# A change to a kernel

A Trainium2 kernel in Tile. Each change is traced through the code before it is run; then its result is given, and at the end why.

## The inputs

From the reference program:

~~~python
D_MODEL = 1024
BATCH = 1
SEQ = 256
DEPTH = 2
HEAD_DIM = 64
D_MIX = D_MODEL
GROUP_W = D_MIX // 4
N_HEADS_A = GROUP_W // HEAD_DIM
N_HEADS_B = GROUP_W // HEAD_DIM
N_GROUPS_C = 4
N_GROUPS_D = 4
MOBA_BLOCK = 256
MOBA_TOPK = 3
QBLOCK = 128
ROPE_THETA = 500000.0
ROPE_DIM = HEAD_DIM // 4
SGU_CHUNK = 128
POOL_WINDOWS = (2, 4, 8, 16)
D_FF = 2816
CONV_WIDTH = 3
DN_ALPHA = (2 * DEPTH) ** 0.25
DN_BETA = (8 * DEPTH) ** -0.25
LN_EPS = 1e-5
IN_SIZES = (GROUP_W, GROUP_W, GROUP_W, GROUP_W, GROUP_W, GROUP_W, N_HEADS_B, GROUP_W, GROUP_W, GROUP_W)
IN_SPLITS = tuple(int(s) for s in np.cumsum(IN_SIZES)[:-1])
N_IN = int(sum(IN_SIZES))
kernel_name = "hybrid_moba_fox_sgu_pool_block"
_drawn_inputs = setup_inputs
def setup_inputs(seed: int = 0) -> dict:
    key = jax.random.key(seed)
    ks = jax.random.split(key, 20)
    L = DEPTH
    nrm = jax.random.normal
    f32 = jnp.float32
    ch = GROUP_W // N_GROUPS_D
    return {
        'x': nrm(ks[0], (BATCH, SEQ, D_MODEL), f32),
        'w_in': nrm(ks[1], (L, D_MODEL, N_IN), f32) * D_MODEL ** -0.5,
        'b_forget': 3.0 + 0.1 * nrm(ks[2], (L, N_HEADS_B), f32),
        'sgu_ln_g': 1.0 + 0.05 * nrm(ks[3], (L, GROUP_W), f32),
        'sgu_ln_b': 0.02 * nrm(ks[4], (L, GROUP_W), f32),
        'sgu_w': nrm(ks[5], (L, N_GROUPS_C, SGU_CHUNK, SGU_CHUNK), f32) * SGU_CHUNK ** -0.5,
        'sgu_b': 1.0 + 0.1 * nrm(ks[6], (L, N_GROUPS_C, SGU_CHUNK), f32),
        'pool_w': nrm(ks[7], (L, N_GROUPS_D, ch, ch), f32) * ch ** -0.5,
        'pool_scale': 1.0 + 0.1 * nrm(ks[8], (L, GROUP_W), f32),
        'w_o': nrm(ks[9], (L, D_MIX, D_MODEL), f32) * D_MIX ** -0.5 * DN_BETA,
        'ln1_g': 1.0 + 0.05 * nrm(ks[10], (L, D_MODEL), f32),
        'ln1_b': 0.02 * nrm(ks[11], (L, D_MODEL), f32),
        'w_up': nrm(ks[12], (L, D_MODEL, 2 * D_FF), f32) * D_MODEL ** -0.5,
        'conv_w': nrm(ks[13], (L, CONV_WIDTH, 2 * D_FF), f32) * CONV_WIDTH ** -0.5,
        'conv_b': 0.02 * nrm(ks[14], (L, 2 * D_FF), f32),
        'w_down': nrm(ks[15], (L, D_FF, D_MODEL), f32) * D_FF ** -0.5 * DN_BETA,
        'ln2_g': 1.0 + 0.05 * nrm(ks[16], (L, D_MODEL), f32),
        'ln2_b': 0.02 * nrm(ks[17], (L, D_MODEL), f32),
    }
def setup_inputs(seed=0):
    import zlib
    import numpy as np
    out = dict(_drawn_inputs(seed))
    spreads = {}
    factors = {'b_forget': 64.0,
     'sgu_ln_g': 8.0,
     'sgu_ln_b': 33.377,
     'sgu_b': 3.328,
     'pool_scale': 2.709,
     'conv_b': 6.606}
    for name, (base, spread) in spreads.items():
        noise = np.random.default_rng([zlib.crc32(name.encode()), seed]).standard_normal(out[name].shape)
        drawn = base * np.exp(spread * noise) if base else spread * noise
        out[name] = __import__('jax').numpy.asarray(drawn.astype(out[name].dtype))
    for name, factor in factors.items():
        out[name] = (out[name] * factor).astype(out[name].dtype)
    return out
~~~

## The kernel

This version passes the check below.

~~~python
import math
from contextlib import ExitStack
import concourse.bass as bass
import concourse.tile as tile
from concourse import mybir
from concourse._compat import with_exitstack
F32 = mybir.dt.float32
F32R = mybir.dt.float32r
AF = mybir.ActivationFunctionType
ALU = mybir.AluOpType
AX = mybir.AxisListType
P = 128
S = 256
DM = 1024
DEPTH = 2
NKT = DM // P
DFF = 2816
NPAIR = DFF // P
HD = 64
ALPHA = (2 * DEPTH) ** 0.25
LN_EPS = 1e-5
MASK = -(2.0**100)
RAWS = 5
UNITS = 9
AHEAD = 4
NTOK = 3
NSKEW_DN = 6
WU = 1040
W2 = 7
YB = 8
O_ORDER = (4, 5, 2, 3, 6, 7, 0, 1)
DOWN_AFTER = {j: (j - 1,) for j in range(6, NPAIR)}
DOWN_AFTER.update({3: (0,), 4: (1, 2), 5: (3, 4), NPAIR: (NPAIR - 1,)})
CW_COS, CW_SIN, CW_ID, CW_TRI, CW_MASK, CW_INV = 0, 512, 1024, 1152, 1408, 1536
CW = 2048
@with_exitstack
def hybrid_block(ctx, tc, x, xT, wA1, wA2, wA3, wZ, wO, wU, wD, lnp, vecs, sguwT, colp, convp, poolw, consts, out):
    nc = tc.nc
    ctx.enter_context(nc.allow_low_precision("float32r parts of an exact split"))
    cpool = ctx.enter_context(tc.tile_pool(name="cpool", bufs=1))
    wpool = ctx.enter_context(tc.tile_pool(name="wpool", bufs=2))
    apool = ctx.enter_context(tc.tile_pool(name="apool", bufs=2))
    ppool = ctx.enter_context(tc.tile_pool(name="ppool", bufs=8, space=bass.MemoryType.PSUM))
    def psum():
        return ppool.tile([P, 512], F32, tag="ps", name="ps")
    cst = cpool.tile([P, CW], F32, name="cst")
    cos2 = cst[:, CW_COS:CW_COS + 512]
    sin2 = cst[:, CW_SIN:CW_SIN + 512]
    ident = cst[:, CW_ID:CW_ID + P]
    tri = cst[:, CW_TRI:CW_TRI + 256]
    inv = cst[:, CW_INV:CW_INV + 512].rearrange("p (g t) -> p g t", g=2)
    ident_r = cpool.tile([P, P], F32R, name="ident_r")
    mask_r = cpool.tile([P, P], F32R, name="mask_r")
    tri_r = cpool.tile([P, 256], F32R, name="tri_r")
    neghalf = cpool.tile([P, 4], F32, name="neghalf")
    stream = []
    index = {}
    def plan(key, src, width):
        index[key] = len(stream)
        stream.append((src, width))
    for l in range(DEPTH):
        for i in range(4):
            plan((l, "A1", i), wA1[l, i], 1024)
        for i in range(2):
            plan((l, "A2", i), wA2[l, i], 1040)
        for i in range(2):
            plan((l, "A3", i), wA3[l, i], 1024)
        for i in range(10):
            plan((l, "Z", i), wZ[l, i], 1024)
        for i, kt in enumerate(O_ORDER):
            plan((l, "O", kt), wO[l, kt], 1024)
        for j in range(NPAIR + 4):
            if j < NPAIR:
                for c in range(2):
                    plan((l, "U", j, c), wU[l, j, c], 1024)
            for kt in DOWN_AFTER.get(j, ()):
                plan((l, "D", kt), wD[l, kt], 1024)
    units = {}
    loaded = {}
    done = {"dma": 0, "split": 0}
    def load_one(pieces=1):
        i = done["dma"]
        src, width = stream[i]
        raw = wpool.tile([P, WU], F32, tag="raw", name="raw", bufs=RAWS)
        n = width // pieces
        for p in range(pieces):
            nc.sync.dma_start(raw[:, p * n:(p + 1) * n], src[:, p * n:(p + 1) * n])
        loaded[i] = raw
        done["dma"] += 1
    def split_one(pieces=1):
        i = done["split"]
        width = stream[i][1]
        while done["dma"] <= i:
            load_one(pieces)
        raw = loaded.pop(i)
        h = wpool.tile([P, WU], F32R, tag="wh", name="wh", bufs=UNITS)
        lo = wpool.tile([P, WU], F32R, tag="wl", name="wl", bufs=UNITS)
        n = width // pieces
        for p in range(pieces):
            ps = slice(p * n, (p + 1) * n)
            nc.scalar.copy(h[:, ps], raw[:, ps])
            nc.vector.tensor_sub(lo[:, ps], raw[:, ps], h[:, ps].bitcast(F32))
        units[i] = (h, lo)
        done["split"] += 1
        while done["dma"] < min(done["split"] + RAWS, len(stream)):
            load_one()
    def weights(key, ahead=AHEAD):
        i = index[key]
        while done["split"] <= min(i + ahead, len(stream) - 1):
            split_one()
        return units[i]
    xTh = cpool.tile([P, NKT, S], F32R, name="xTh")
    xTl = cpool.tile([P, NKT, S], F32R, name="xTl")
    x_sb = [None, None]
    def load_x():
        for m in range(2):
            x_sb[m] = apool.tile([P, DM], F32, tag=f"x{m}", name=f"x{m}", bufs=1)
            nc.sync.dma_start(x_sb[m], x[m * P:(m + 1) * P, :])
    for g, kn in enumerate((1, 1, 2, 4)):
        k0 = (0, 1, 2, 4)[g]
        ks = slice(k0, k0 + kn)
        xt = wpool.tile([P, WU], F32, tag="raw", name="xt", bufs=RAWS)
        xv = xt[:, :kn * S].rearrange("p (k t) -> p k t", k=kn)
        nc.sync.dma_start(xv, xT[:, ks, :])
        if g == 0:
            load_one(2)
        nc.scalar.copy(xTh[:, ks, :], xv)
        nc.vector.tensor_sub(xTl[:, ks, :], xv, xTh[:, ks, :].bitcast(F32))
        if g == 1:
            split_one(2)
        elif g > 1:
            split_one()
    nc.gpsimd.memset(neghalf, -0.5)
    nc.sync.dma_start(cst, consts)
    weights((0, "A1", 3), 0)
    nc.vector.tensor_copy(ident_r, ident)
    nc.vector.tensor_copy(mask_r, cst[:, CW_MASK:CW_MASK + P])
    nc.vector.tensor_copy(tri_r, tri)
    def bcast_rows(src, n):
        return bass.AP(tensor=src.tensor, offset=src.offset, ap=[[0, P], [1, n]])
    lay = {}
    def load_layer(l):
        d = {}
        d["vec"] = apool.tile([P, 516], F32, tag="vec", name="vec", bufs=1)
        nc.sync.dma_start(d["vec"], bcast_rows(vecs[l], 516))
        d["col"] = apool.tile([P, 6], F32, tag="col", name="col")
        nc.sync.dma_start(d["col"], colp[l])
        d["sw"] = apool.tile([P, 4, P], F32, tag="sw", name="sw", bufs=1)
        nc.sync.dma_start(d["sw"], sguwT[l])
        nc.gpsimd.affine_select(out=d["sw"], in_=d["sw"], pattern=[[0, 4], [1, P]], compare_op=ALU.is_ge,
                                fill=0.0, base=0, channel_multiplier=-1)
        d["pw"] = apool.tile([P, 2, P], F32, tag="pw", name="pw", bufs=1)
        nc.sync.dma_start(d["pw"], poolw[l])
        lay[l] = d
    def load_conv(l):
        cv = apool.tile([P, 4, 2 * NPAIR], F32, tag="conv", name="conv", bufs=1)
        nc.sync.dma_start(cv, convp[l])
        lay[l]["conv"] = cv
    def load_ln(l, which):
        t = apool.tile([P, 2, DM], F32, tag="lnp", name="lnp", bufs=1)
        row = lnp[l, which]
        nc.sync.dma_start(t, bass.AP(tensor=row.tensor, offset=row.offset, ap=[[0, P], [DM, 2], [1, DM]]))
        return t
    def layer_norm(m, acc, ln, final):
        r = apool.tile([P, DM], F32, tag="r", name="r", bufs=1)
        st = apool.tile([P, 2, 6], F32, tag="lnst", name="lnst")
        for n in range(2):
            ns = slice(512 * n, 512 * n + 512)
            nc.vector.scalar_tensor_tensor(r[:, ns], x_sb[m][:, ns], ALPHA, acc[n], op0=ALU.mult, op1=ALU.add)
            nc.vector.bn_stats(st[:, n, :], r[:, ns])
        mv = apool.tile([P, 4], F32, tag="mv", name="mv")
        nc.vector.bn_aggr(mv[:, 0:2], st.rearrange("p a b -> p (a b)"))
        nc.gpsimd.tensor_scalar(mv[:, 2:3], mv[:, 1:2], LN_EPS, None, op0=ALU.add)
        nc.gpsimd.tensor_tensor(mv[:, 3:4], mv[:, 2:3], neghalf[:, 0:1], op=ALU.pow)
        xn = apool.tile([P, DM], F32, tag=f"x{m}", name=f"x{m}", bufs=1)
        for n in range(2):
            ns = slice(512 * n, 512 * n + 512)
            nc.vector.scalar_tensor_tensor(r[:, ns], r[:, ns], mv[:, 0:1], ln[:, 0, ns],
                                           op0=ALU.subtract, op1=ALU.mult)
        for n in range(2):
            ns = slice(512 * n, 512 * n + 512)
            nc.vector.scalar_tensor_tensor(xn[:, ns], r[:, ns], mv[:, 3:4], ln[:, 1, ns],
                                           op0=ALU.mult, op1=ALU.add)
            if final:
                nc.sync.dma_start(out[m * P:(m + 1) * P, ns], xn[:, ns])
        x_sb[m] = xn
        def turn(n):
            tp = psum()
            for k in range(4):
                nc.tensor.transpose(tp[:, k * P:(k + 1) * P], xn[:, 512 * n + k * P:512 * n + (k + 1) * P], ident)
            tv = tp.rearrange("p (k t) -> p k t", k=4)
            ks, ms = slice(4 * n, 4 * n + 4), slice(m * P, (m + 1) * P)
            nc.scalar.copy(xTh[:, ks, ms], tv)
            nc.vector.tensor_sub(xTl[:, ks, ms], tv, xTh[:, ks, ms].bitcast(F32))
        return turn
    def y_transposed(ysb, yh, yl):
        tp = psum()
        for m in range(2):
            nc.tensor.transpose(tp[:, m * P:(m + 1) * P], ysb[:, m, :], ident)
        nc.scalar.copy(yh, tp[:, :S])
        nc.vector.tensor_sub(yl, tp[:, :S], yh.bitcast(F32))
    def mixer(l, norm2):
        d = lay[l]
        vec = d["vec"]
        yT = {}
        for kt in range(NKT):
            yh = apool.tile([P, S], F32R, tag="yh", name="yh", bufs=YB)
            yl = apool.tile([P, S], F32R, tag="yl", name="yl", bufs=YB)
            yT[kt] = (yh, yl)
        V, U, VN = [], [], []
        zf = apool.tile([P, 2, 4], F32, tag="zf", name="zf")
        tok = {}
        def tokens(key, m):
            wd, nk = {"A1": (512, 2), "A2": (260, 4), "A3": (256, 4)}[key]
            ms = slice(m * P, (m + 1) * P)
            acc = psum()
            for k in range(NKT):
                h, lo = weights((l, key, k // nk))
                o = (k % nk) * wd
                wh, wl = h[:, o:o + wd], lo[:, o:o + wd]
                a = acc[:, :wd]
                nc.tensor.matmul(a, xTh[:, k, ms], wh, start=(k == 0), stop=False)
                nc.tensor.matmul(a, xTh[:, k, ms], wl, start=False, stop=False)
                nc.tensor.matmul(a, xTl[:, k, ms], wh, start=False, stop=(k == NKT - 1))
            if key == "A1":
                v = apool.tile([P, 512], F32, tag=f"v{m}", name="v", bufs=1)
                nc.scalar.copy(v, acc)
                V.append(v)
            elif key == "A2":
                u = apool.tile([P, S], F32, tag="u", name="u")
                nc.scalar.activation(u, acc[:, :256], AF.Gelu)
                nc.vector.tensor_add(zf[:, m, :], acc[:, 256:260], vec[:, 512:516])
                U.append(u)
            else:
                gv = apool.tile([P, 4, HD], F32, tag="gv", name="gv")
                nc.scalar.activation(gv.rearrange("p g c -> p (g c)"), acc[:, :256], AF.Gelu)
                st = apool.tile([P, 4, 6], F32, tag="sst", name="sst")
                mv = apool.tile([P, 4, 2], F32, tag="smv", name="smv")
                rs = apool.tile([P, 2, 4], F32, tag="srs", name="srs")
                for g in range(4):
                    nc.vector.bn_stats(st[:, g, :], gv[:, g, :])
                for g in range(4):
                    nc.vector.bn_aggr(mv[:, g, :], st[:, g, :])
                nc.gpsimd.tensor_scalar(rs[:, 0, :], mv[:, :, 1], LN_EPS, None, op0=ALU.add)
                nc.gpsimd.tensor_tensor(rs[:, 1, :], rs[:, 0, :], neghalf, op=ALU.pow)
                for g in range(4):
                    nc.vector.tensor_scalar(gv[:, g, :], gv[:, g, :], mv[:, g, 0:1], rs[:, 1, g:g + 1],
                                            op0=ALU.subtract, op1=ALU.mult)
                gf = gv.rearrange("p g c -> p (g c)")
                nc.gpsimd.tensor_mul(gf, gf, vec[:, 0:256])
                nc.gpsimd.tensor_add(gf, gf, vec[:, 256:512])
                VN.append(gv)
        order = (("A1", 0), ("A1", 1), ("A2", 0), ("A2", 1), ("A3", 0), ("A3", 1))
        if norm2 is not None:
            order = (("A1", 0), ("A2", 0), ("A1", 1), ("A2", 1), ("A3", 0), ("A3", 1))
        for i, (key, m) in enumerate(order):
            tokens(key, m)
            if i == 0 and norm2 is not None:
                turn1 = norm2()
            if i == 1 and norm2 is not None:
                turn1(0)
                turn1(1)
        if norm2 is None:
            load_x()
        zz = zf.rearrange("p m h -> p (m h)")
        nz = apool.tile([P, 8], F32, tag="nz", name="nz")
        w = apool.tile([P, 8], F32, tag="w", name="w")
        t1 = apool.tile([P, 8], F32, tag="t1", name="t1")
        s1 = apool.tile([P, 8], F32, tag="s1", name="s1")
        s2 = apool.tile([P, 8], F32, tag="s2", name="s2")
        pl = apool.tile([P, 8], F32, tag="pl", name="pl")
        nlog = apool.tile([P, 2, 4], F32, tag="nlog", name="nlog")
        nlf = nlog.rearrange("p m h -> p (m h)")
        nh = apool.tile([P, 2, 4], F32R, tag="nh", name="nh")
        nl = apool.tile([P, 2, 4], F32R, tag="nl", name="nl")
        cq = apool.tile([P, 2, 4], F32, tag="cq", name="cq")
        def forget_gates():
            nc.vector.scalar_tensor_tensor(nz, zz, -1.0, zz, op0=ALU.mult, op1=ALU.min)
            nc.scalar.activation(w, nz, AF.Exp)
            nc.vector.tensor_scalar(t1, w, 2.0, None, op0=ALU.add)
            nc.vector.reciprocal(t1, t1)
            nc.vector.tensor_mul(s1, w, t1)
            nc.vector.tensor_mul(s2, s1, s1)
            nc.vector.tensor_scalar(pl, s2, 1.0 / 15, None, op0=ALU.mult)
            for c in (13, 11, 9, 7, 5, 3):
                nc.vector.scalar_tensor_tensor(pl, pl, 1.0 / c, s2, op0=ALU.add, op1=ALU.mult)
            nc.vector.scalar_tensor_tensor(pl, pl, 1.0, s1, op0=ALU.add, op1=ALU.mult)
            nc.vector.tensor_scalar(t1, zz, 0.0, None, op0=ALU.min)
            nc.vector.scalar_tensor_tensor(nlf, pl, 2.0, t1, op0=ALU.mult, op1=ALU.subtract)
            nc.vector.tensor_copy(nh, nlog)
            nc.vector.tensor_sub(nl, nlog, nh.bitcast(F32))
        def cumulate():
            cps = psum()
            nc.tensor.matmul(cps[:, 0:4], tri[:, 0:P], nlog[:, 0, :], start=True, stop=True)
            nc.tensor.matmul(cps[:, 4:8], tri[:, P:2 * P], nlog[:, 0, :], start=True, stop=False)
            nc.tensor.matmul(cps[:, 4:8], tri[:, 0:P], nlog[:, 1, :], start=False, stop=True)
            nc.vector.tensor_scalar(cq.rearrange("p m h -> p (m h)"), cps[:, 0:8], -1.0, None, op0=ALU.mult)
        yc = [apool.tile([P, 2, P], F32, tag="yc", name="yc") for _ in range(2)]
        def gating():
            for m in range(2):
                ps = psum()
                for g in range(4):
                    gs = slice(g * HD, (g + 1) * HD)
                    nc.tensor.matmul(ps[:, gs], d["sw"][:, g, :], VN[m][:, g, :], start=True, stop=True)
                for g in range(4):
                    gs = slice(g * HD, (g + 1) * HD)
                    nc.vector.scalar_tensor_tensor(yc[g // 2][:, m, (g % 2) * HD:(g % 2 + 1) * HD], ps[:, gs],
                                                   d["col"][:, g:g + 1], U[m][:, gs], op0=ALU.add, op1=ALU.mult)
        def gating_out():
            for kt in range(2):
                y_transposed(yc[kt], *yT[4 + kt])
        zacc = {}
        def feature(i, c):
            if c == 0:
                zacc[i] = psum()
            h, lo = weights((l, "Z", 2 * i + c))
            a = zacc[i][:, c * S:(c + 1) * S]
            for k in range(NKT):
                wh, wl = h[:, k * P:(k + 1) * P], lo[:, k * P:(k + 1) * P]
                nc.tensor.matmul(a, wh, xTh[:, k, :], start=(k == 0), stop=False)
                nc.tensor.matmul(a, wh, xTl[:, k, :], start=False, stop=False)
                nc.tensor.matmul(a, wl, xTh[:, k, :], start=False, stop=(k == NKT - 1))
        att = {}
        def rotary(i, z_i):
            acc = zacc[z_i]
            z = apool.tile([P, 512], F32, tag="w2", name="zrot", bufs=W2)
            nc.scalar.copy(z, acc)
            sw = apool.tile([P, 512], F32, tag="w2", name="swp", bufs=W2)
            nc.vector.stream_shuffle(sw, z, [(q + 8) % 16 if q < 16 else q for q in range(32)])
            nc.gpsimd.tensor_mul(sw, sw, sin2)
            qk = apool.tile([P, 2, S], F32, tag="w2", name="qk", bufs=W2)
            qf = qk.rearrange("p a t -> p (a t)")
            nc.vector.tensor_mul(qf, acc, cos2)
            nc.vector.tensor_add(qf, qf, sw)
            att[0, i] = {"qk": qk}
        def forget(i, z_i):
            acc = zacc[z_i]
            qk = apool.tile([P, 2, S], F32, tag="w2", name="qk", bufs=W2)
            nc.scalar.mul(qk[:, 0, :], acc[:, :S], HD ** -0.5)
            nc.scalar.copy(qk[:, 1, :], acc[:, S:])
            att[1, i] = {"qk": qk}
        def scores(mx, i):
            t = att[mx, i]
            qk = t["qk"]
            nm = apool.tile([P, 2, 2], F32, tag="nm", name="nm")
            sm = t["sm"] = apool.tile([P, 2, 2], F32, tag="sm", name="sm")
            sc = []
            for hh in range(2):
                rows = slice(hh * HD, (hh + 1) * HD)
                ps = psum()
                sc.append(ps)
                for m in range(2):
                    o, n = (0, P) if m == 0 else (P, 2 * P)
                    a, dg = ps[:, o:o + n], ps[:, o + n - P:o + n]
                    nc.tensor.matmul(a, qk[rows, 0, m * P:(m + 1) * P], qk[rows, 1, 0:n], start=True, stop=False)
                    if mx == 1:
                        for part in (nh, nl):
                            hd = 2 * i + hh
                            nc.tensor.matmul(a, part[:, 0, hd:hd + 1].to_broadcast([P, P]), tri_r[:, 0:n],
                                             start=False, stop=False)
                            if m == 1:
                                nc.tensor.matmul(dg, part[:, 1, hd:hd + 1].to_broadcast([P, P]), tri_r[:, 0:P],
                                                 start=False, stop=False)
                    nc.tensor.matmul(dg, ident_r, mask_r, start=False, stop=True)
                for m in range(2):
                    o, n = (0, P) if m == 0 else (P, 2 * P)
                    nc.vector.reduce_max(nm[:, m, hh:hh + 1], ps[:, o:o + n], axis=AX.X, negate=True)
            if mx == 1:
                cqv = cq[:, :, 2 * i:2 * i + 2]
                nm2 = apool.tile([P, 2, 2], F32, tag="nm2", name="nm2")
                nc.vector.tensor_sub(nm2, nm, cqv)
                nc.vector.tensor_add(nm2, nm2, cqv)
                nm = nm2
            t["pr"] = []
            for hh in range(2):
                pr = apool.tile([P, 384], F32, tag="pr", name="pr", bufs=3)
                for m in range(2):
                    o, n = (0, P) if m == 0 else (P, 2 * P)
                    nc.scalar.activation(pr[:, o:o + n], sc[hh][:, o:o + n], AF.Exp, bias=nm[:, m, hh:hh + 1],
                                         scale=1.0, accum_out=sm[:, m, hh:hh + 1])
                t["pr"].append(pr)
        def turned(mx, i):
            t = att[mx, i]
            t["pt"] = []
            for hh in range(2):
                tp = psum()
                for b in range(3):
                    nc.tensor.transpose(tp[:, b * P:(b + 1) * P], t["pr"][hh][:, b * P:(b + 1) * P], ident)
                pt = apool.tile([P, 384], F32, tag="pt", name="pt")
                nc.scalar.copy(pt, tp[:, :384])
                t["pt"].append(pt)
        def values(mx, i):
            t = att[mx, i]
            yps = psum()
            for hh in range(2):
                pt = t["pt"][hh]
                vs = slice(256 * mx + HD * (2 * i + hh), 256 * mx + HD * (2 * i + hh + 1))
                y0 = yps[:, hh * HD:(hh + 1) * HD]
                y1 = yps[:, P + hh * HD:P + (hh + 1) * HD]
                nc.tensor.matmul(y0, pt[:, 0:P], V[0][:, vs], start=True, stop=True)
                nc.tensor.matmul(y1, pt[:, P:2 * P], V[0][:, vs], start=True, stop=False)
                nc.tensor.matmul(y1, pt[:, 2 * P:3 * P], V[1][:, vs], start=False, stop=True)
            ri = apool.tile([P, 4], F32, tag="ri", name="ri")
            nc.vector.reciprocal(ri, t["sm"].rearrange("p m h -> p (m h)"))
            ysb = t["y"] = apool.tile([P, 2, P], F32, tag="ysb", name="ysb")
            nc.vector.tensor_tensor(ysb.rearrange("p m (h c) -> p (m h) c", h=2),
                                    yps[:, :256].rearrange("p (a c) -> p a c", c=HD),
                                    ri[:, :, None].to_broadcast([P, 4, HD]), op=ALU.mult)
        def attended(mx, i):
            y_transposed(att[mx, i]["y"], *yT[2 * mx + i])
        pool = {}
        def pooling(z_i):
            acc = zacc[z_i]
            W = 16 + S
            pp = apool.tile([P, 2, W], F32, tag="w2", name="pp", bufs=W2)
            nc.gpsimd.memset(pp[:, :, 0:16], 0.0)
            nc.scalar.copy(pp[:, :, 16:], acc.rearrange("p (a t) -> p a t", a=2))
            a2 = apool.tile([P, 2, W], F32, tag="w2", name="a2", bufs=W2)
            a4 = apool.tile([P, 2, W], F32, tag="w2", name="a4", bufs=W2)
            a8 = apool.tile([P, 2, W], F32, tag="w2", name="a8", bufs=W2)
            a16 = a8[:, 1, :]
            a8 = a8[:, 0, :]
            nc.gpsimd.tensor_add(a2[:, :, 1:], pp[:, :, 1:], pp[:, :, :W - 1])
            nc.gpsimd.tensor_add(a4[:, :, 3:], a2[:, :, 3:], a2[:, :, 1:W - 2])
            nc.gpsimd.tensor_add(a8[:, 7:], a4[:, 1, 7:], a4[:, 1, 3:W - 4])
            nc.gpsimd.tensor_add(a16[:, 16:], a8[:, 16:], a8[:, 8:W - 8])
            po = pool["po"] = apool.tile([P, 2, S], F32, tag="w2", name="po", bufs=W2)
            lo, hi = slice(0, HD), slice(HD, P)
            nc.gpsimd.tensor_mul(po[lo, 0, :], a2[lo, 0, 16:], inv[lo, 0, :])
            nc.gpsimd.tensor_mul(po[hi, 0, :], a4[hi, 0, 16:], inv[hi, 0, :])
            nc.gpsimd.tensor_mul(po[lo, 1, :], a8[lo, 16:], inv[lo, 1, :])
            nc.gpsimd.tensor_mul(po[hi, 1, :], a16[hi, 16:], inv[hi, 1, :])
            nc.gpsimd.tensor_sub(po, po, pp[:, :, 16:])
        def pool_out():
            ps = psum()
            for g in range(2):
                nc.tensor.matmul(ps[:, g * S:(g + 1) * S], d["pw"][:, g, :], pool["po"][:, g, :], start=True, stop=True)
            for g in range(2):
                yd = apool.tile([P, S], F32, tag="yd", name="yd", bufs=1)
                nc.vector.tensor_scalar(yd, ps[:, g * S:(g + 1) * S], d["col"][:, 4 + g:5 + g], None, op0=ALU.mult)
                yh, yl = yT[6 + g]
                nc.scalar.copy(yh, yd)
                nc.vector.tensor_sub(yl, yd, yh.bitcast(F32))
        oacc = {}
        def project(kt, ms):
            h, lo = weights((l, "O", kt))
            yh, yl = yT[kt]
            for m in ms:
                for n in range(2):
                    if (m, n) not in oacc:
                        oacc[m, n] = psum()
                first, last = kt == O_ORDER[0], kt == O_ORDER[-1]
                sl = slice(m * P, (m + 1) * P)
                for n in range(2):
                    ns = slice(512 * n, 512 * n + 512)
                    nc.tensor.matmul(oacc[m, n], yh[:, sl], h[:, ns], start=first, stop=False)
                    nc.tensor.matmul(oacc[m, n], yh[:, sl], lo[:, ns], start=False, stop=False)
                    nc.tensor.matmul(oacc[m, n], yl[:, sl], h[:, ns], start=False, stop=last)
        both = (0, 1)
        feature(0, 0)
        forget_gates()
        feature(0, 1)
        pooling(0)
        feature(1, 0)
        cumulate()
        feature(1, 1)
        forget(0, 1)
        gating()
        feature(2, 0)
        scores(1, 0)
        gating_out()
        feature(2, 1)
        forget(1, 2)
        turned(1, 0)
        feature(3, 0)
        values(1, 0)
        scores(1, 1)
        feature(3, 1)
        rotary(0, 3)
        attended(1, 0)
        turned(1, 1)
        feature(4, 0)
        values(1, 1)
        scores(0, 0)
        feature(4, 1)
        rotary(1, 4)
        attended(1, 1)
        turned(0, 0)
        pool_out()
        project(4, both)
        values(0, 0)
        project(5, both)
        attended(0, 0)
        scores(0, 1)
        project(2, both)
        turned(0, 1)
        project(3, both)
        values(0, 1)
        for kt in (6, 7):
            project(kt, (0,))
        attended(0, 1)
        for kt in (0, 1):
            project(kt, (0,))
        load_conv(l)
        ln = load_ln(l, 0)
        turn0 = layer_norm(0, [oacc[0, 0], oacc[0, 1]], ln, False)
        for i, kt in enumerate((6, 7, 0, 1)):
            project(kt, (1,))
            if i >= 2:
                turn0(i - 2)
        return lambda: layer_norm(1, [oacc[1, 0], oacc[1, 1]], ln, False)
    def ffn(l, norm1):
        cv = lay[l]["conv"]
        acc = {}
        pss, toks, gs = {}, {}, {}
        def up_tokens(j, m):
            ps = psum()
            ms = slice(m * P, (m + 1) * P)
            for k in range(NKT):
                h, lo = weights((l, "U", j, k // 4))
                wh, wl = h[:, (k % 4) * S:(k % 4 + 1) * S], lo[:, (k % 4) * S:(k % 4 + 1) * S]
                a = ps[:, :S]
                nc.tensor.matmul(a, xTh[:, k, ms], wh, start=(k == 0), stop=False)
                nc.tensor.matmul(a, xTh[:, k, ms], wl, start=False, stop=False)
                nc.tensor.matmul(a, xTl[:, k, ms], wh, start=False, stop=(k == NKT - 1))
            t = apool.tile([P, S], F32, tag="tk", name="tk", bufs=NTOK + 1)
            nc.scalar.copy(t, ps[:, :S])
            toks[j, m] = t
        def turn(j):
            ps = pss[j] = psum()
            for c in range(2):
                for m in range(2):
                    nc.tensor.transpose(ps[:, c * S + m * P:c * S + (m + 1) * P], toks[j, m][:, c * P:(c + 1) * P], ident)
        def up(j):
            ps = pss[j] = psum()
            for c in range(2):
                h, lo = weights((l, "U", j, c))
                a = ps[:, c * S:(c + 1) * S]
                for k in range(NKT):
                    wh, wl = h[:, k * P:(k + 1) * P], lo[:, k * P:(k + 1) * P]
                    nc.tensor.matmul(a, wh, xTh[:, k, :], start=(k == 0), stop=False)
                    nc.tensor.matmul(a, wh, xTl[:, k, :], start=False, stop=False)
                    nc.tensor.matmul(a, wl, xTh[:, k, :], start=False, stop=(k == NKT - 1))
        def gate(j):
            ps = pss[j]
            t = []
            for c in range(2):
                ch = j + c * NPAIR
                a = apool.tile([P, S], F32, tag=f"cv{c}", name="cva")
                z = ps[:, c * S:(c + 1) * S]
                nc.scalar.activation(a, z, AF.Identity, bias=cv[:, 3, ch:ch + 1], scale=cv[:, 2, ch:ch + 1])
                nc.vector.scalar_tensor_tensor(a[:, 1:], z[:, :S - 1], cv[:, 1, ch:ch + 1], a[:, 1:],
                                               op0=ALU.mult, op1=ALU.add)
                nc.vector.scalar_tensor_tensor(a[:, 2:], z[:, :S - 2], cv[:, 0, ch:ch + 1], a[:, 2:],
                                               op0=ALU.mult, op1=ALU.add)
                t.append(a)
            nc.scalar.activation(t[0], t[0], AF.Silu)
            nc.vector.tensor_mul(t[1], t[0], t[1])
            gh = apool.tile([P, S], F32R, tag="yh", name="gh", bufs=YB)
            gl = apool.tile([P, S], F32R, tag="yl", name="gl", bufs=YB)
            nc.scalar.copy(gh, t[1])
            nc.vector.tensor_sub(gl, t[1], gh.bitcast(F32))
            gs[j] = gh, gl
        def down(j, m):
            h, lo = weights((l, "D", j))
            ms = slice(m * P, (m + 1) * P)
            gh, gl = gs[j]
            for n in range(2):
                if (m, n) not in acc:
                    acc[m, n] = psum()
            for n in range(2):
                ns = slice(512 * n, 512 * n + 512)
                nc.tensor.matmul(acc[m, n], gh[:, ms], h[:, ns], start=(j == 0), stop=False)
                nc.tensor.matmul(acc[m, n], gh[:, ms], lo[:, ns], start=False, stop=False)
                nc.tensor.matmul(acc[m, n], gl[:, ms], h[:, ns], start=False, stop=(j == NPAIR - 1))
        for j in range(NTOK):
            up_tokens(j, 0)
            if j == 0:
                turn1 = norm1()
                ln = load_ln(l, 1)
            if j == NTOK - 1:
                turn1(0)
                turn1(1)
        for j in range(NTOK):
            up_tokens(j, 1)
            if j >= 1:
                turn(j - 1)
                gate(j - 1)
        late = []
        for j in range(NTOK, NPAIR):
            up(j)
            if j == NTOK:
                turn(NTOK - 1)
                gate(NTOK - 1)
            gate(j)
            for kt in DOWN_AFTER.get(j, ()):
                down(kt, 0)
                if kt < NPAIR - NSKEW_DN:
                    down(kt, 1)
                else:
                    late.append(kt)
        if l + 1 < DEPTH:
            load_layer(l + 1)
        for kt in late[:2]:
            down(kt, 1)
        last = NPAIR - 1
        down(last, 0)
        turn0 = layer_norm(0, [acc[0, 0], acc[0, 1]], ln, l == DEPTH - 1)
        rest = late[2:] + [last]
        for i, kt in enumerate(rest):
            down(kt, 1)
            if l + 1 < DEPTH and i >= len(rest) - 2:
                turn0(i - len(rest) + 2)
        return lambda: layer_norm(1, [acc[1, 0], acc[1, 1]], ln, l == DEPTH - 1)
    load_layer(0)
    norm2 = None
    for l in range(DEPTH):
        norm1 = mixer(l, norm2)
        norm2 = ffn(l, norm1)
    norm2()
def _constants(np):
    c = np.zeros((P, CW), np.float32)
    pos = np.arange(S, dtype=np.float64)
    half = HD // 8
    freq = 500000.0 ** (-np.arange(0, 2 * half, 2, dtype=np.float64) / (2 * half))
    ang = (pos[None, :].astype(np.float32) * freq[:, None].astype(np.float32)).astype(np.float64)
    cos, sin = np.ones((HD, S)), np.zeros((HD, S))
    cos[:half] = cos[half:2 * half] = np.cos(ang)
    sin[:half], sin[half:2 * half] = -np.sin(ang), np.sin(ang)
    for h in range(2):
        rows = slice(h * HD, (h + 1) * HD)
        c[rows, CW_COS:CW_COS + S], c[rows, CW_COS + S:CW_COS + 2 * S] = cos / 8, cos
        c[rows, CW_SIN:CW_SIN + S], c[rows, CW_SIN + S:CW_SIN + 2 * S] = sin / 8, sin
    c[:, CW_ID:CW_ID + P] = np.eye(P)
    i = np.arange(P)
    c[:, CW_TRI:CW_TRI + P] = i[:, None] <= i[None, :]
    c[:, CW_TRI + P:CW_TRI + 2 * P] = 1.0
    c[:, CW_MASK:CW_MASK + P] = np.where(i[None, :] <= i[:, None], 0.0, MASK)
    for g, win in enumerate((2, 4, 8, 16)):
        cnt = np.minimum(np.arange(S) + 1, win)
        o = CW_INV + (g // 2) * S
        c[(g % 2) * HD:(g % 2 + 1) * HD, o:o + S] = 1.0 / cnt
    return c
def _layout(np, a):
    L = DEPTH
    f = {k: np.asarray(v) for k, v in a.items()}
    w = f["w_in"].reshape(L, NKT, P, -1).transpose(0, 2, 1, 3)
    aq, ak, av, bq, bk, bv, bf, cu, cv, dp = np.split(w, list(np.cumsum([256] * 6 + [4] + [256] * 2)), axis=3)
    c = np.ascontiguousarray
    g1 = np.concatenate([av, bv], 3).reshape(L, P, 4, 2 * 512).transpose(0, 2, 1, 3)
    up = f["w_up"].reshape(L, NKT, P, 2, NPAIR, P)
    wU = up.transpose(0, 4, 3, 2, 1, 5).reshape(L, NPAIR, 2, P, -1).copy()
    tok = up[:, :, :, :, :NTOK].reshape(L, 2, 4, P, 2, NTOK, P)
    wU[:, :NTOK] = tok.transpose(0, 5, 1, 3, 2, 4, 6).reshape(L, NTOK, 2, P, -1)
    d = {
        "x": f["x"].reshape(S, DM),
        "xT": f["x"].reshape(S, NKT, P).transpose(2, 1, 0),
        "wA1": g1,
        "wA2": np.concatenate([cu, bf], 3).reshape(L, P, 2, 4 * 260).transpose(0, 2, 1, 3),
        "wA3": cv.reshape(L, P, 2, 4 * 256).transpose(0, 2, 1, 3),
        "wZ": np.stack([t[..., i * P:(i + 1) * P].reshape(L, P, -1) for t, i in (
            (dp, 0), (dp, 1), (bq, 0), (bk, 0), (bq, 1), (bk, 1), (aq, 0), (ak, 0), (aq, 1), (ak, 1))], 1),
        "wO": f["w_o"].reshape(L, NKT, P, DM),
        "wU": wU,
        "wD": f["w_down"].reshape(L, NPAIR, P, DM),
        "lnp": np.stack([f["ln1_g"], f["ln1_b"], f["ln2_g"], f["ln2_b"]], 1).reshape(L, 2, 2, DM),
        "vecs": np.concatenate([f["sgu_ln_g"], f["sgu_ln_b"], f["b_forget"]], 1),
        "sguwT": f["sgu_w"].transpose(0, 3, 1, 2),
        "colp": np.concatenate([f["sgu_b"].transpose(0, 2, 1), f["pool_scale"].reshape(L, 2, P).transpose(0, 2, 1)], 2),
        "convp": np.concatenate([f["conv_w"], f["conv_b"][:, None]], 1).reshape(L, 4, 2 * NPAIR, P).transpose(0, 3, 1, 2),
    }
    pw = np.zeros((L, P, 2, P), np.float32)
    for g in range(4):
        r = slice((g % 2) * HD, (g % 2 + 1) * HD)
        pw[:, r, g // 2, r] = f["pool_w"][:, g]
    d["poolw"] = pw
    d["consts"] = _constants(np)
    return {k: c(v) for k, v in d.items()}
def kernel(**inputs):
    import numpy as _np
    import concourse.bacc as _bacc
    import concourse.tile as _tile
    from concourse.bass_utils import run_bass_kernel_spmd as _run
    nc = _bacc.Bacc("TRN2", target_bir_lowering=False, num_devices=1)
    arrays, args = {}, []
    for name, a in _layout(_np, inputs).items():
        arrays[f"in_{name}_dram"] = a
        args.append(nc.dram_tensor(f"in_{name}_dram", a.shape, F32, kind="ExternalInput").ap())
    args.append(nc.dram_tensor("out_0_dram", (S, DM), F32, kind="ExternalOutput").ap())
    with _tile.TileContext(nc) as tc:
        hybrid_block(tc, *args)
    r = _run(nc, [arrays], core_ids=[0])
    return r.results[0]["out_0_dram"].reshape(1, S, DM)
~~~

## The check

Each version is built for the chip and then run in the instruction-level simulator with its race detector on. The run must end, and the outputs must be finite and agree with the reference within bounds. A version can fail by a data race, a semaphore race, a deadlock, NaN or inf, wrong values, a read of memory that it has not written, or a refusal by the build. The simulator fills memory that was never written with NaN and refuses most reads of bytes that still belong to an earlier tile. Tile gives a tile its slot at its first write; tiles of one tag take their slots in the order in which the code first writes them, while other ready work may be reordered; a deadlock over slots is found when the kernel is built.

## Change 1, to the kernel above

~~~diff
--- before.py
+++ after.py
@@ -1,5 +1,5 @@
 import math
-from contextlib import ExitStack
+from contextlib import ExitStack, nullcontext
 import concourse.bass as bass
 import concourse.tile as tile
 from concourse import mybir
@@ -22,7 +22,7 @@
 MASK = -(2.0**100)
 RAWS = 5
 UNITS = 9
-AHEAD = 4
+AHEAD = 3
 NTOK = 3
 NSKEW_DN = 6
 WU = 1040
@@ -78,6 +78,9 @@
     units = {}
     loaded = {}
     done = {"dma": 0, "split": 0}
+    behind = [None]
+    def fence():
+        return tc.issue_after(behind[0].ins) if behind[0] is not None else nullcontext()
     def load_one(pieces=1):
         i = done["dma"]
         src, width = stream[i]
@@ -99,7 +102,8 @@
         for p in range(pieces):
             ps = slice(p * n, (p + 1) * n)
             nc.scalar.copy(h[:, ps], raw[:, ps])
-            nc.vector.tensor_sub(lo[:, ps], raw[:, ps], h[:, ps].bitcast(F32))
+            with fence():
+                nc.vector.tensor_sub(lo[:, ps], raw[:, ps], h[:, ps].bitcast(F32))
         units[i] = (h, lo)
         done["split"] += 1
         while done["dma"] < min(done["split"] + RAWS, len(stream)):
@@ -116,11 +120,10 @@
         for m in range(2):
             x_sb[m] = apool.tile([P, DM], F32, tag=f"x{m}", name=f"x{m}", bufs=1)
             nc.sync.dma_start(x_sb[m], x[m * P:(m + 1) * P, :])
-    for g, kn in enumerate((1, 1, 2, 4)):
-        k0 = (0, 1, 2, 4)[g]
+    for g, (k0, kn) in enumerate(((0, 1), (1, 1), (2, 2), (4, 2), (6, 2))):
         ks = slice(k0, k0 + kn)
-        xt = wpool.tile([P, WU], F32, tag="raw", name="xt", bufs=RAWS)
-        xv = xt[:, :kn * S].rearrange("p (k t) -> p k t", k=kn)
+        xt = apool.tile([P, 2, S], F32, tag="w2", name="xt", bufs=W2)
+        xv = xt[:, :kn, :]
         nc.sync.dma_start(xv, xT[:, ks, :])
         if g == 0:
             load_one(2)
@@ -179,8 +182,8 @@
                                            op0=ALU.subtract, op1=ALU.mult)
         for n in range(2):
             ns = slice(512 * n, 512 * n + 512)
-            nc.vector.scalar_tensor_tensor(xn[:, ns], r[:, ns], mv[:, 3:4], ln[:, 1, ns],
-                                           op0=ALU.mult, op1=ALU.add)
+            behind[0] = nc.vector.scalar_tensor_tensor(xn[:, ns], r[:, ns], mv[:, 3:4], ln[:, 1, ns],
+                                                       op0=ALU.mult, op1=ALU.add)
             if final:
                 nc.sync.dma_start(out[m * P:(m + 1) * P, ns], xn[:, ns])
         x_sb[m] = xn
@@ -210,18 +213,21 @@
         V, U, VN = [], [], []
         zf = apool.tile([P, 2, 4], F32, tag="zf", name="zf")
         tok = {}
-        def tokens(key, m):
+        def tokens(key, ms):
             wd, nk = {"A1": (512, 2), "A2": (260, 4), "A3": (256, 4)}[key]
-            ms = slice(m * P, (m + 1) * P)
-            acc = psum()
+            accs = {m: psum() for m in ms}
             for k in range(NKT):
                 h, lo = weights((l, key, k // nk))
                 o = (k % nk) * wd
                 wh, wl = h[:, o:o + wd], lo[:, o:o + wd]
-                a = acc[:, :wd]
-                nc.tensor.matmul(a, xTh[:, k, ms], wh, start=(k == 0), stop=False)
-                nc.tensor.matmul(a, xTh[:, k, ms], wl, start=False, stop=False)
-                nc.tensor.matmul(a, xTl[:, k, ms], wh, start=False, stop=(k == NKT - 1))
+                for m in ms:
+                    a, t = accs[m][:, :wd], slice(m * P, (m + 1) * P)
+                    nc.tensor.matmul(a, xTh[:, k, t], wh, start=(k == 0), stop=False)
+                    nc.tensor.matmul(a, xTh[:, k, t], wl, start=False, stop=False)
+                    nc.tensor.matmul(a, xTl[:, k, t], wh, start=False, stop=(k == NKT - 1))
+            for m in ms:
+                token_results(key, m, accs[m])
+        def token_results(key, m, acc):
             if key == "A1":
                 v = apool.tile([P, 512], F32, tag=f"v{m}", name="v", bufs=1)
                 nc.scalar.copy(v, acc)
@@ -250,16 +256,19 @@
                 nc.gpsimd.tensor_mul(gf, gf, vec[:, 0:256])
                 nc.gpsimd.tensor_add(gf, gf, vec[:, 256:512])
                 VN.append(gv)
-        order = (("A1", 0), ("A1", 1), ("A2", 0), ("A2", 1), ("A3", 0), ("A3", 1))
-        if norm2 is not None:
-            order = (("A1", 0), ("A2", 0), ("A1", 1), ("A2", 1), ("A3", 0), ("A3", 1))
-        for i, (key, m) in enumerate(order):
-            tokens(key, m)
-            if i == 0 and norm2 is not None:
-                turn1 = norm2()
-            if i == 1 and norm2 is not None:
-                turn1(0)
-                turn1(1)
+        if norm2 is None:
+            for key in ("A1", "A2", "A3"):
+                tokens(key, (0, 1))
+        else:
+            tokens("A1", (0,))
+            turn1 = norm2()
+            tokens("A2", (0,))
+            turn1(0)
+            turn1(1)
+            tokens("A1", (1,))
+            tokens("A2", (1,))
+            tokens("A3", (0,))
+            tokens("A3", (1,))
         if norm2 is None:
             load_x()
         zz = zf.rearrange("p m h -> p (m h)")
@@ -688,6 +697,7 @@
         args.append(nc.dram_tensor(f"in_{name}_dram", a.shape, F32, kind="ExternalInput").ap())
     args.append(nc.dram_tensor("out_0_dram", (S, DM), F32, kind="ExternalOutput").ap())
     with _tile.TileContext(nc) as tc:
-        hybrid_block(tc, *args)
+        with tc.manual_schedule(engines={mybir.EngineType.PE}):
+            hybrid_block(tc, *args)
     r = _run(nc, [arrays], core_ids=[0])
     return r.results[0]["out_0_dram"].reshape(1, S, DM)
~~~

### Trace

1. The hunks, in order.
 - The import adds `nullcontext`.
 - `AHEAD` goes from 4 to 3, so tags `wh` and `wl` (9 slots each) are written less far ahead.
 - `behind` and `fence()` are new.
 - The `tensor_sub` that fills `lo` is traced inside `fence()`.
 - The start-up x loads become five groups of at most 2 k-tiles, in tag `w2` (7 slots) instead of `raw` (5 slots).
 - `layer_norm` stores its last Vector instruction in `behind[0]`.
 - `tokens` takes a tuple, opens one PSUM tile per m, and hands each to `token_results`.
 - The token order is written out for both cases.
 - The whole kernel is traced under `tc.manual_schedule(engines={PE})`.

2. Does `AHEAD = 3` leave a unit unwritten? `weights` runs `while done["split"] <= min(i + ahead, ...)`, so unit i is always split before `units[i]` is returned. Only the lead shrinks.

3. The fence. On the first trips `behind[0]` is None and `nullcontext()` works as a context. After the first `layer_norm`, `behind[0].ins` is an instruction traced earlier, and each later `tensor_sub` gets an edge back to it. Both are Vector instructions, so an order-only edge is enough; the subtraction's data waits on `raw` and `h` still come from tile tracking. Could this edge close a cycle? The stored instruction needs `mv`, `r`, `ln` and `acc`. Those accumulators come from matmuls traced before it, and these use units split before it, none of which is fenced on it. Every such edge points backward. Slot waits are the only edges that can point forward; steps 6 to 8 take them.

4. Start-up loads. `((0,1),(1,1),(2,2),(4,2),(6,2))` covers k 0 to 7 once each. `xt` is [128, 2, 256], and `xt[:, :kn, :]` has the shape of `xT[:, ks, :]` and of `xTh[:, ks, :]`. For kn=1 only the first half is written and only it is read. Size is 2048 bytes, below the 2176 bytes of `pp` in the same tag, so the pool does not grow. Five tiles fit in seven slots, and their readers follow at once.
 Splits: g=1 does unit 0, then g=2, 3, 4 do units 1, 2, 3. `weights((0, "A1", 3), 0)` now finds `done["split"]` = 4 and does nothing. Unit 0's raw was loaded by `load_one(2)` in halves of 512 and split in the same halves. After the first split, DMA count reaches 6, with raw tiles 1 to 5 live, exactly five slots. After the fourth it reaches 9, with tiles 4 to 8 live.

5. The new `tokens`. For (0, 1), two banks are opened and their groups interleave by k. Each `start=(k == 0)` clears bits over its own bank only, and the two accumulators are different tiles, so neither clears the other. Each bank sees the same three products in the same order as before. `token_results` uses `m`, `acc`, `zf`, `vec`, `V`, `U` and `VN`; neither `wd` nor `ms` occurs in it. It is defined before the first call. `V`, `U` and `VN` are appended m=0 then m=1 in both branches. A1 fills all 512 columns that `nc.scalar.copy(v, acc)` reads; A2 fills 260 and A3 256, as read. In the other branch the order A1(0), `norm2()`, A2(0), both turns, A1(1) equals the old one. `turn1` rewrites only the m=1 columns of `xTh` and `xTl`, whose readers in A1(1) come after.

6. With PE held in written order, can a matmul wait for a unit slot freed only by a later matmul? For layer 1, number A1 as 0..3, A2 as 4, 5 and A3 as 6, 7. A1(0) splits to 6. A2(0) uses 5 and splits to 8: nine live units, 0 to 8, since A1(1) still needs 0..3. Nine slots suffice. A3(0) then reaches 10, after A1(1) and A2(1) have released 0 to 5.
 For the O weights, the m=0 pass reaches position 7 and splits to 10; positions 4 to 10 make seven live.
 In `ffn`, number U0..U2 as 0..5, then U3, U3, D0 as 6, 7, 8. The m=0 pass splits to 8, nine live again. Late: D16..D20 are 52, 55, 58, 61, 64. At `down(20, 0)` these five live with 65, 66, 67: eight. After `down(16, 1)` and `down(17, 1)`, `down(21, 0)` holds 58, 61, 64 and 65 to 68: seven. Slots come from a free pool, so the held tiles do not block a rotation. No future reader is needed.

7. PSUM, eight banks. Start-up holds two token accumulators. In the mixer, before projection, at most a `zacc`, two score tiles and a few short tiles are open. From `project(4, both)` four `oacc` banks stay open; `scores(0, 1)` adds two, and turned and value tiles one at a time. When `ffn` begins, `oacc[1, 0]` and `oacc[1, 1]` remain until `norm1()`, which comes after one `up_tokens`. Later there are four `acc` banks plus `up` and `turn` tiles. The count stays within eight in written order, and each evacuation rests on earlier PE work.

8. One slot wait does point forward: tag `tk` has `NTOK + 1` = 4 slots. Tiles (0,0), (1,0), (2,0), (0,1) fill them, and the copy for (1,1) waits for `turn(0)`, written after it. Does PE reach `turn(0)`? Its matmuls for (1,1) write only PSUM and finish without the copy, and `turn(0)` reads only `toks[0, 0]` and `toks[0, 1]`. So PE passes and two slots free. `up_tokens(2, 1)` then has a slot, and `turn(1)` finds (1,1) copied. The copy on ScalarE would be harmful only if queued ahead of something `turn(0)` needs; (0,1) was the earlier tile of that tag and is written first.
 `yh`/`yl`: at `gate(21)`, pairs 16 to 21 are live, six of eight. `pr` peaks at two live pairs' worth of one score call, within three. In `w2`, `po` plus the three of `rotary` is four, within seven.

9. Single-slot tags next to the fence: `r`, `x0`, `x1` and `lnp`. `xn` replaces `x_sb[m]` whose last reader, the multiply by `ALPHA`, is earlier. `load_ln(l, 1)` follows `norm1()`. Neither waits on a subtraction that is fenced on a later `layer_norm` instruction.

10. Does fixing PE order expose a shared-bank group? In `cumulate`, columns 0:4 are finished before 4:8 starts. In `scores`, m=0 closes before m=1 opens. The PSUM page of the Trainium skill says `first_mm` clears bits, not data, so finished columns keep their values.

11. What cannot be seen is the builder's body of `manual_schedule` and whether the returned object carries `.ins`; the printed lines do not contradict either. The riskiest new combination is held PE order with nine units live at layer 1's A2(0), closed by `UNITS = 9` with `AHEAD = 3`. Next is the `tk` wait, closed by `turn(0)` reading only the j=0 tiles. No value changes. The forecast is a pass.

Verdict before the run: it passes the check (chance of passing: 87 in 100).

### Result

The version passed the check.

## Why change 1 passed

A near version deadlocked:

~~~text
DeadlockException: Deadlock detected!
Tile xt_103 (needed by I-104, InstDMACopy from kernel.py::124) is waiting for a slot of tag 'raw' of pool 'wpool' (bufs=5); all of that tag's slots are held by raw_101, raw_93, raw_95, raw_97, raw_99.
If the tiles on a line above must be live at the same time, raise bufs= for their tag or give some of them another tag.
  line 690, in kernel: with _tile.TileContext(nc) as tc:
~~~

From that version to this one (the hunks that bear on the fault; 7 others are left out):

~~~diff
--- before.py
+++ after.py
@@ -117,9 +121,8 @@
             x_sb[m] = apool.tile([P, DM], F32, tag=f"x{m}", name=f"x{m}", bufs=1)
             nc.sync.dma_start(x_sb[m], x[m * P:(m + 1) * P, :])
-    for g, kn in enumerate((1, 1, 2, 4)):
-        k0 = (0, 1, 2, 4)[g]
+    for g, (k0, kn) in enumerate(((0, 1), (1, 1), (2, 2), (4, 2), (6, 2))):
         ks = slice(k0, k0 + kn)
-        xt = wpool.tile([P, WU], F32, tag="raw", name="xt", bufs=RAWS)
-        xv = xt[:, :kn * S].rearrange("p (k t) -> p k t", k=kn)
+        xt = apool.tile([P, 2, S], F32, tag="w2", name="xt", bufs=W2)
+        xv = xt[:, :kn, :]
         nc.sync.dma_start(xv, xT[:, ks, :])
         if g == 0:
@@ -689,5 +698,5 @@
     args.append(nc.dram_tensor("out_0_dram", (S, DM), F32, kind="ExternalOutput").ap())
     with _tile.TileContext(nc) as tc:
-        with tc.manual_schedule():
+        with tc.manual_schedule(engines={mybir.EngineType.PE}):
             hybrid_block(tc, *args)
     r = _run(nc, [arrays], core_ids=[0])
~~~

The easiest place to break was start-up, where x tiles and weight tiles are prefetched together. After the first `split_one(2)`, `while done["dma"] < min(done["split"] + RAWS, len(stream))` loads until the DMA count is 6, so units 1 to 5 hold all five `raw` slots.

In the near version the next x tile, at g=2, also took tag `raw`. Its slot could come only from splitting unit 1, and that split is written after the copy and `tensor_sub` that read this x tile. Under `tc.manual_schedule()`, which by its arguments and this result likely holds every engine to written order, ScalarE and VectorE could not take the split first. The message fits: `xt_103` waits, and five tiles named `raw_` hold the tag.

The passing version writes `tag="w2"` for `xt`: five x tiles in seven slots, never competing with the prefetch. It also holds only `mybir.EngineType.PE`, leaving ScalarE and VectorE free. Either change alone would likely suffice (not run). The starting kernel shared `raw` too and passed, protected by having no manual schedule, so a ready split could overtake the blocked x copy.

The deciding rule is that a slot must not wait for a release queued behind its own reader. The message states the slot wait; the code gives the order.

On a chip. No chip run of this version is shown, and a pass in the simulator leaves that open.

The trace in hindsight. The forecast was right. Step 4 decided it: `xt` in `w2`, and raw tiles 1 to 5 in "exactly five slots". It did not ask what a shared tag would do once those five are full. Step 8 tested a forward slot wait, but only for `tk`. The recounts agree: nine units live at layer 1's A2(0) and at the first `ffn` pass, eight at `down(20, 0)`, seven at `down(21, 0)`, six `yh` pairs at `gate(21)`. No step's conclusion is false, but step 8's four for `w2` is not that tag's peak: `pooling` has `pp`, `a2`, `a4`, `a8` and `po` live together, five of seven. Step 11 left open the body of `manual_schedule` and whether the result has `.ins`; the pass settles that both build and run here. The ranking of nine live units as riskiest is not borne out by the near run, which stopped at `raw`.

To carry over. When a change fixes engine order, check at each prefetch that fills a tag whether the next tile of that tag can get a slot without a release written after its own readers. Start-up loads that borrow the prefetch tag need this check first.
